# A change to a kernel

A Trainium2 kernel in Tile. Each change is traced through the code before it is run; then its result is given, and at the end why.

## The inputs

From the reference program:

~~~python
D_MODEL = 1024
BATCH = 1
SEQ = 1024
DEPTH = 1
HEAD_DIM = 64
A_HEADS = D_MODEL // 4 // HEAD_DIM
A_QK_DIM = HEAD_DIM // 2
B_HEADS = D_MODEL // 2 // HEAD_DIM
C_HEADS = D_MODEL // 4 // HEAD_DIM
C_PAIRS = ((128, 1), (512, 4), (2048, 16))
C_GROUPS = len(C_PAIRS)
A_W = A_HEADS * HEAD_DIM
B_W = B_HEADS * HEAD_DIM
C_W = C_HEADS * HEAD_DIM
MIX_W = A_W + B_W + C_W
A_OFF = 0
B_OFF = A_OFF + 3 * A_W
F_OFF = B_OFF + 3 * B_W
C_OFF = F_OFF + B_HEADS
N_IN = C_OFF + 3 * C_GROUPS * C_W
D_FF = 4 * D_MODEL
N_BUCKETS = 32
MAX_DISTANCE = 2048
N_BIAS_HEADS = A_HEADS + C_GROUPS * C_HEADS
Q_BLOCK = 128
NORM_EPS = 1e-6
NEG_INF = -1e30
kernel_name = "hybrid_diff_fox_dilated_trunk"
_drawn_inputs = setup_inputs
def setup_inputs(seed: int = 0) -> dict:
    key = jax.random.key(seed)
    ks = jax.random.split(key, 16)
    L, D = DEPTH, D_MODEL
    def nrm(k, shape, s):
        return jax.random.normal(k, shape, jnp.float32) * s
    return {
        'x': nrm(ks[0], (BATCH, SEQ, D), 1.0),
        'norm1_g': 1.0 + nrm(ks[1], (L, D), 0.02),
        'w_in': nrm(ks[2], (L, D, N_IN), D ** -0.5),
        'b_f': 2.0 + nrm(ks[3], (L, B_HEADS), 0.1),
        'lam_q1': nrm(ks[4], (L, A_QK_DIM), 0.1),
        'lam_k1': nrm(ks[5], (L, A_QK_DIM), 0.1),
        'lam_q2': nrm(ks[6], (L, A_QK_DIM), 0.1),
        'lam_k2': nrm(ks[7], (L, A_QK_DIM), 0.1),
        'diff_norm_g': 1.0 + nrm(ks[8], (L, HEAD_DIM), 0.02),
        'w_o': nrm(ks[9], (L, MIX_W, D), MIX_W ** -0.5),
        'norm2_g': 1.0 + nrm(ks[10], (L, D), 0.02),
        'w_1': nrm(ks[11], (L, D, D_FF), D ** -0.5),
        'w_2': nrm(ks[12], (L, D_FF, D), D_FF ** -0.5),
        'rel_bias': nrm(ks[13], (N_BUCKETS, N_BIAS_HEADS), 0.5),
        'final_g': 1.0 + nrm(ks[14], (D,), 0.02),
    }
def setup_inputs(seed=0):
    import zlib
    import numpy as np
    out = dict(_drawn_inputs(seed))
    spreads = {}
    factors = {'norm1_g': 3.124,
     'b_f': 2.948,
     'lam_q1': 2.78,
     'lam_k1': 3.419,
     'lam_q2': 6.747,
     'lam_k2': 6.459,
     'diff_norm_g': 7.68,
     'norm2_g': 3.423,
     'final_g': 2.9}
    for name, (base, spread) in spreads.items():
        noise = np.random.default_rng([zlib.crc32(name.encode()), seed]).standard_normal(out[name].shape)
        drawn = base * np.exp(spread * noise) if base else spread * noise
        out[name] = jnp.asarray(drawn.astype(out[name].dtype))
    for name, factor in factors.items():
        out[name] = (out[name] * factor).astype(out[name].dtype)
    return out
~~~

## The kernel

This version passes the check below. Parts that the changes do not touch are left out, as marked.

~~~python
import math
from contextlib import ExitStack
import numpy as np
import concourse.bass as bass
import concourse.tile as tile
from concourse import bass_utils, mybir
from concourse._compat import with_exitstack
F32 = mybir.dt.float32
F32R = mybir.dt.float32r
AF = mybir.ActivationFunctionType
ALU = mybir.AluOpType
PSUM = bass.MemoryType.PSUM
DRAM = bass.MemoryType.DRAM
P = 128
S = 1024
DM = 1024
DFF = 4096
NB = 8
# ... lines 19 to 25 stand in the diff
C_OFF = 2312
DILS = (1, 4, 16)
VA = 1151
VC = 383
VG3 = 127
VOFF = (VA, VA + VC, VA + 2 * VC)
VL = VA + 2 * VC + VG3
def _bucket(dist):
    d = np.maximum(dist, 0)
    df = np.maximum(d, 1).astype(np.float32)
    large = 16 + (np.log(df / np.float32(16)) / np.float32(math.log(2048 / 16))
                  * np.float32(16)).astype(np.int32)
    return np.where(d < 16, d, np.minimum(large, 31))
def _onehot():
# ... lines 40 to 44 left out
    j = 1023 - np.arange(VA)
    put(0, VA, j, j >= 0, 1)
    j = 255 - np.arange(VC)
    for g in range(2):
        put(VOFF[g], VC, j, (j >= 0) & (j <= 128), DILS[g])
    j = 63 - np.arange(VG3)
    put(VOFF[2], VG3, j, j >= 0, DILS[2])
    return oh
def dap(ap, offset, dims):
    return bass.AP(tensor=ap.tensor, offset=ap.offset + offset, ap=dims)
@with_exitstack
def trunk_kernel(ctx, tc, x, norm1_g, w_in, b_f, lam_q1, lam_k1, lam_q2, lam_k2,
                 diff_norm_g, w_o, norm2_g, w_1, w_2, rel_bias, final_g, onehot, out):
    nc = tc.nc
    V, G, A, T = nc.vector, nc.gpsimd, nc.scalar, nc.tensor
    dma = nc.sync.dma_start
# ... lines 61 to 63 left out
    def pool(name, bufs, space=None):
        kw = {} if space is None else dict(space=space)
# ... lines 66 to 76 left out
    ps_d = pool("ps_d", 2, PSUM)
    ps_s = pool("ps_s", 2, PSUM)
    ps_t = pool("ps_t", 2, PSUM)
    ps_o = pool("ps_o", 2, PSUM)
# ... lines 81 to 87 left out
    def qtile(shape, dt, name):
        return qp.tile(shape, dt, tag="q", name=name)
    def wtile(shape, dt, name):
        return wp.tile(shape, dt, tag="w", name=name)
    def rtile(shape, name):
        return rp.tile(shape, F32, tag="r", name=name)
    def vtile(shape, dt, name):
        return vp.tile(shape, dt, tag="v", name=name)
    def ttile(shape, name):
        return tp.tile(shape, F32, tag="t", name=name)
    def stile(shape, name, bufs=None):
        kw = {} if bufs is None else dict(bufs=bufs)
        return sp.tile(shape, F32, tag=name, name=name, **kw)
    state = {}
    ident = const.tile([P, P], F32, name="ident")
    G.memset(ident, 0.0)
    G.affine_select(out=ident, in_=ident, pattern=[[-1, P]], compare_op=ALU.not_equal,
# ... lines 105 to 107 left out
    above = ttile([P, P], "above")
    G.memset(above, 0.0)
    G.affine_select(out=above, in_=above, pattern=[[-1, P]], compare_op=ALU.is_ge,
                    fill=NEG, base=0, channel_multiplier=1)
# ... lines 112 to 120 left out
        A.activation(junk, src, AF.Square, accum_out=ss)
# ... lines 122 to 133 left out
    def norm_transpose(sb, src, g_bc, dst, name):
        xh = ptile([P, DM], F32, name)
        y = row_rstd(src, xh)
        V.scalar_tensor_tensor(xh, src, y, g_bc, op0=ALU.mult, op1=ALU.mult)
        half, c0 = sb // 4, (sb % 4) * P
        for q in range(2):
            pt = ps_t.tile([P, 512], F32, tag="t", name="pt")
            for k in range(4):
                kk = 4 * q + k
                T.transpose(pt[:, k * P:(k + 1) * P], xh[:, kk * P:(kk + 1) * P], ident)
            for k2 in range(2):
                src_ps = pt[:, k2 * 256:(k2 + 1) * 256].rearrange("p (k s) -> p k s", k=2)
                hi = dst[0][half][2 * q + k2][:, :, c0:c0 + P]
                lo = dst[1][half][2 * q + k2][:, :, c0:c0 + P]
                A.activation(hi, src_ps, AF.Copy)
# ... lines 149 to 154 left out
    for sb in range(NB):
        xt = vtile([P, DM], F32, "xt")
        dma(xt, x[sb * P:(sb + 1) * P, :])
        norm_transpose(sb, xt, g1_bc, hT, "xh")
    rb = const.tile([33, 16], F32, name="rb")
    G.memset(rb[32:33, :], NEG)
    nc.scalar.dma_start(rb[0:32, :], rel_bias)
    vec_d = dp.tile([16, VL], F32, name="vec_d")
    for c in range(4):
        n = min(512, VL - 512 * c)
        oh = qtile([33, 512], F32, "oh")
        nc.scalar.dma_start(oh[:, :n], onehot[:, 512 * c:512 * c + n])
        pv = ps_o.tile([P, 512], F32, tag="o", name="pv")
        T.matmul(pv[:16, :n], rb, oh[:, :n], start=True, stop=True)
        vs = qtile([16, 512], F32, "vs")
# ... lines 170 to 172 left out
    for off, n, r0, rows in ((0, VA, 0, P), (VOFF[0], VC, 4, P), (VOFF[1], VC, 8, P),
                             (VOFF[2], VG3, 12, 64)):
        t = dp.tile([rows, 4, n], F32, name=f"rep{r0}")
        nc.scalar.dma_start(t[:, :, :], dap(vec_d[:, :], r0 * VL + off,
                                            [[0, rows], [VL, 4], [1, n]]))
        rep.append(t)
    def toeplitz(dst, r, h, n, rows, width):
        a = rep[r][:, :, :]
        nc.scalar.dma_start(dst, dap(a, h * n + rows - 1, [[4 * n - 1, rows], [1, width]]))
    lams = ttile([P, 6, 32], "lams")
    for i, v in enumerate((lam_q1, lam_k1, lam_q2, lam_k2)):
        nc.scalar.dma_start(lams[:, i, :], dap(v, 0, [[0, P], [1, 32]]))
    lam_init = 0.8 - 0.6 * math.exp(-0.3 * 0)
    ldot = const.tile([P, 2], F32, name="ldot")
    for i in range(2):
        V.tensor_tensor_reduce(out=lams[:, 4 + i, :], in0=lams[:, 2 * i, :], in1=lams[:, 2 * i + 1, :],
                               scale=1.0, scalar=0.0, op0=ALU.mult, op1=ALU.add,
                               accum_out=ldot[:, i:i + 1])
    lexp = const.tile([P, 2], F32, name="lexp")
    A.activation(lexp, ldot, AF.Exp)
    nlam = const.tile([P, 1], F32, name="nlam")
    V.tensor_tensor(nlam, lexp[:, 0:1], lexp[:, 1:2], op=ALU.subtract)
    V.tensor_scalar(nlam, nlam, lam_init, -1.0, op0=ALU.add, op1=ALU.mult)
    dg2 = const.tile([P, 1], F32, name="dg2")
    for hh in range(2):
        nc.scalar.dma_start(dg2[hh * 64:(hh + 1) * 64, :], dap(diff_norm_g, 0, [[1, 64], [1, 1]]))
    bf_bc = const.tile([P, 8], F32, name="bf_bc")
    nc.scalar.dma_start(bf_bc, dap(b_f, 0, [[0, P], [1, 8]]))
    mix_d = dp.tile([768, S], F32, name="mix_d")
    mx = [[None] * 4, [None] * 4]
    def load_split(src_rows, shape, name):
        raw = rtile(shape, "raw")
        dma(raw, src_rows)
        wh = wtile(shape, F32R, name + "h")
        wl = wtile(shape, F32R, name + "l")
        A.activation(wh, raw, AF.Copy)
        G.tensor_tensor(wl, raw, wh.bitcast(F32), op=ALU.subtract)
        return wh, wl
    def proj_T(c0, evac):
        wh, wl = load_split(w_in[:, c0:c0 + P].rearrange("(k p) n -> p k n", p=P), [P, 8, P], "wq")
        for half in range(2):
            ps = ps_d.tile([P, 512], F32, tag="d", name="psd")
            for k in range(8):
                hh = hT[0][half][k // 2][:, k % 2, :]
                hl = hT[1][half][k // 2][:, k % 2, :]
# ... lines 218 to 225 stand in the diff
        for kh in range(2):
            rows = w_in[kh * 512:(kh + 1) * 512, c0:c0 + nv].rearrange("(k p) n -> p k n", p=P)
            ws.append(load_split(rows, [P, 4, nv], "wv"))
        vt = [[], []]
        per = 1 if nf else 2
        for sb in range(NB):
            half, s0 = sb // 4, (sb % 4) * P
            if sb % 4 == 0:
                for p in range(2):
                    vt[p].append(vtile([P, 4, 256], F32R, "vt"))
            if sb % per == 0:
                ps = ps_d.tile([P, 512], F32, tag="d", name="psd")
            dst = ps[:, (sb % per) * 256:(sb % per) * 256 + nv]
            for k in range(8):
                wh, wl = ws[k // 4]
                hh = hT[0][half][k // 2][:, k % 2, s0:s0 + P]
                hl = hT[1][half][k // 2][:, k % 2, s0:s0 + P]
# ... lines 243 to 248 stand in the diff
                    o = vt[p][half][:, b0:b0 + per, :].rearrange("p s (h t d) -> p s h t d", h=2, t=2)
                    i = ps[:, :per * 256].rearrange("p (s h d) -> p s h d", s=per, d=64)
                    i = i[:, :, 2 * p:2 * p + 2, :]
                    A.activation(o[:, :, :, 0, :], i, AF.Copy)
                    V.tensor_tensor(o[:, :, :, 1, :], i, o[:, :, :, 0, :].bitcast(F32),
# ... lines 254 to 260 stand in the diff
        lo = utile([P, S], F32R, "alo")
        def evac(ps, half):
            cs = slice(half * 512, (half + 1) * 512)
            A.activation(hi[:, cs], ps, AF.Copy, scale=scale)
            V.scalar_tensor_tensor(lo[:, cs], ps, scale, hi[:, cs].bitcast(F32),
                                   op0=ALU.mult, op1=ALU.subtract)
        yield from proj_T(c0, evac)
        dma(dst[0], hi.bitcast(F32))
        dma(dst[1], lo.bitcast(F32))
    def stack_A(src, u, swap):
        st = utile([P, S], F32R, "sa")
        base = 32 * u * S
        for r in range(2):
            dims = [[0, 2], [S, 32], [1, S]] if not swap else [[P * S, 2], [S, 32], [1, S]]
            dma(st[64 * r:64 * r + 64, :].bitcast(F32),
                dap(src, base + (0 if swap else r * P * S), dims))
        return st
# ... lines 278 to 284 left out
    def stack_q(c0, dil):
        qs = [utile([P, S], F32R, "qs") for _ in range(2)]
        def evac(ps, half):
            for hh in range(2):
                own, oth = slice(hh * 64, hh * 64 + 64), slice(64 - hh * 64, 128 - hh * 64)
                i, o = permuted(ps[own, :], qs[hh][own, :], half, dil)
                A.activation(o, i, AF.Copy, scale=0.125)
                i, o2 = permuted(ps[own, :], qs[hh][oth, :], half, dil)
                V.scalar_tensor_tensor(o2, i, 0.125, o.bitcast(F32), op0=ALU.mult, op1=ALU.subtract)
        yield from proj_T(c0, evac)
        return qs
    def stack_k(c0, dil):
        kh = [utile([P, S], F32R, "kh") for _ in range(2)]
        kl = utile([P, S], F32R, "kl")
        def evac(ps, half):
            for hh in range(2):
                own = slice(hh * 64, hh * 64 + 64)
                i, o = permuted(ps[own, :], kh[hh][own, :], half, dil)
                A.activation(o, i, AF.Copy)
                i, o2 = permuted(ps[own, :], kl[own, :], half, dil)
                V.tensor_tensor(o2, i, o.bitcast(F32), op=ALU.subtract)
        yield from proj_T(c0, evac)
        for hh, t in enumerate(kh):
            own, oth = slice(hh * 64, hh * 64 + 64), slice(64 - hh * 64, 128 - hh * 64)
            dma(t[oth, :].bitcast(F32), t[own, :].bitcast(F32))
        return kh, kl
    def qk_mats(qs, kh, kl, hh, cols):
        own = slice(hh * 64, hh * 64 + 64)
        return [(qs[hh][:, cols], kh[hh]), (qs[hh][own, cols], kl[own, :])]
    def transposed(blocks):
        n = P * len(blocks)
        pt = ps_t.tile([P, 512], F32, tag="t", name="pt")
        for i, b in enumerate(blocks):
            T.transpose(pt[:, i * P:(i + 1) * P], b, ident)
        hi = qtile([P, 512], F32R, "pTh")
        lo = qtile([P, 512], F32R, "pTl")
        A.activation(hi[:, :n], pt[:, :n], AF.Copy)
        V.tensor_tensor(lo[:, :n], pt[:, :n], hi[:, :n].bitcast(F32), op=ALU.subtract)
        return hi, lo
    def prow(wq):
        return qtile([P, 512], F32, "prow") if wq <= 512 else ptile([P, S], F32, "prow")
    def out_sum(po, n, dst, view=lambda a: a):
        u = stile([64, 256], "u", 2)
        A.activation(u[:, :n], po[64:128, :n], AF.Copy)
        V.tensor_tensor(dst, view(po[0:64, :n]), view(u[:, :n]), op=ALU.add)
    def pv_block(po, cols, vt, kb, h, pT, c0, n, first, last):
        lhs = vt[kb // 4][:, kb % 4, h * P:(h + 1) * P]
        for part in range(2):
            T.matmul(po[:, cols:cols + n], lhs, pT[part][:, c0:c0 + n],
# ... lines 334 to 353 stand in the diff
            s = ps_s.tile([P, 512], F32, tag="s", name="s")
            diag = mask and 512 * ch + n == wq
            for i, (q, k) in enumerate(mats):
                T.matmul(s[:, :n], q, k[:, 512 * ch:512 * ch + n],
                         start=(i == 0), stop=(not diag and i == len(mats) - 1))
            if diag:
                T.matmul(s[:, n - P:n], ident_r, above_r, start=False, stop=True)
            V.tensor_tensor_reduce(out=pt[:, 512 * ch:512 * ch + n], in0=s[:, :n],
# ... lines 362 to 367 stand in the diff
    half_ones = const.tile([P, P], F32, name="half_ones")
    G.memset(half_ones, 0.0)
    for hh in range(2):
        G.memset(half_ones[hh * 64:(hh + 1) * 64, hh * 64:(hh + 1) * 64], 1.0 / 64)
    aqk_d = dp.tile([2, 2, 2, P, S], F32, name="aqk_d")
    def project_A(p):
        yield from proj_A(A_OFF + p * P, 32 ** -0.5, aqk_d[0, p])
        yield from proj_A(A_OFF + 256 + p * P, 1.0, aqk_d[1, p])
    def stacks_A(h):
        return [[stack_A(aqk_d[i, h // 2], 2 * (h % 2) + c, i == 1) for c in range(2)]
                for i in range(2)]
# ... lines 379 to 390 stand in the diff
                acc = stile([P, 2, 3], "acc", 6)
# ... lines 392 to 399 stand in the diff
                V.tensor_tensor(r[:, 1:2], r[:, 1:2], nlam, op=ALU.mult)
                G.tensor_scalar(ps[1][:, :wq], ps[1][:, :wq], r[:, 1:2], 1.0,
                                op0=ALU.mult, op1=ALU.mult)
# ... lines 403 to 412 stand in the diff
        G.tensor_tensor(w, oa, oa, op=ALU.mult)
        for half in range(2):
            cs = slice(half * 512, (half + 1) * 512)
            pm = ps_s.tile([P, 512], F32, tag="s", name="s")
            T.matmul(pm, half_ones, w[:, cs], start=True, stop=True)
            V.tensor_scalar(t[:, cs], pm, EPS, None, op0=ALU.add)
        A.activation(y, t, AF.Ln)
        A.activation(y, y, AF.Exp, scale=-0.5)
        G.tensor_tensor(w, y, y, op=ALU.mult)
        V.tensor_tensor(w, w, t, op=ALU.mult)
        V.tensor_scalar(w, w, -0.5, 1.5, op0=ALU.mult, op1=ALU.add)
        G.tensor_tensor(y, y, w, op=ALU.mult)
        V.tensor_tensor(oa, oa, y, op=ALU.mult)
        V.tensor_scalar(oa, oa, dg2, 1.0 - lam_init, op0=ALU.mult, op1=ALU.mult)
        dma(mix_d[p * P:(p + 1) * P, :], oa)
    oc_d = dp.tile([3, 2, P, S], F32, name="oc_d")
    st_d = dp.tile([3, 2, 4, S], F32, name="st_d")
    co_d = dp.tile([3, 4, S], F32, name="co_d")
    def project_C(g, p):
        qs = yield from stack_q(C_OFF + g * 256 + p * P, DILS[g])
        kh, kl = yield from stack_k(C_OFF + 768 + g * 256 + p * P, DILS[g])
        return qs, kh, kl
    def values_C(g):
        vn = yield from proj_v(C_OFF + 1536 + g * 256, 0)
        if g == 0:
            return vn
        vt = []
        for p in range(2):
            v_d = dp.tile([S, 256], F32, name=f"v_d{g}{p}")
            for half in range(2):
                dma(v_d[half * 512:(half + 1) * 512, :].rearrange("(s p) n -> p s n", p=P),
                    vn[p][half].bitcast(F32))
            vt.append(v_d)
        return vt
    def reload_C(g, v_d):
        vt = []
        for u in range(2):
            t = vtile([P, 4, 256], F32R, "vp")
            if g == 1:
                for r in range(2):
                    dma(t[:, 2 * r:2 * r + 2, :].bitcast(F32),
                        dap(v_d[:, :], (2 * u + r) * 256, [[4 * 256, P], [512 * 256, 2], [1, 256]]))
            else:
                for c in range(2):
                    dma(t[c * 64:(c + 1) * 64].bitcast(F32),
                        dap(v_d[:, :], (8 * u + c) * 256, [[16 * 256, 64], [2 * 256, 4], [1, 256]]))
            vt.append(t)
# ... lines 460 to 535 stand in the diff
        sr = stile([32, P], "sr", 1)
        A.activation(sr, pst[:32, :P], AF.Copy)
        for t in range(2):
            dma(st_d[g, t, 2 * p:2 * p + 2, :].rearrange("h (b q) -> (h b) q", q=P),
                sr[16 * t:16 * t + 16, :])
    def combine_C(p):
        cm = qtile([16, 4, 128], F32, "cm")
        cs = qtile([16, 4, 128], F32, "cs")
        ce = qtile([16, 4, 128], F32, "ce")
        nat = [[None] * 3 for _ in range(2)]
        for g in range(3):
            for t, tile_ in ((0, cm), (1, cs)):
# ... lines 548 to 550 left out
                for hd in range(2):
                    base = st_d[g, t, 2 * p + hd:2 * p + hd + 1, :]
                    if g == 0:
                        dma(d[8 * hd:8 * hd + 8, :], dap(base, 0, [[128, 8], [1, 128]]))
                    else:
                        dma(d[8 * hd:8 * hd + 8, :].rearrange("p (r j) -> p r j", r=dl),
                            dap(base, 0, [[nj, 8], [S // dl, dl], [1, nj]]))
# ... lines 558 to 564 left out
        V.tensor_tensor(view(1, nmin), nat[0][0], nat[0][1], op=ALU.min)
        V.tensor_tensor(view(2, nmin), view(2, nmin), nat[0][2], op=ALU.min)
        for g in range(3):
            e = ce[:, g, :]
            V.tensor_tensor(view(g, e), nat[0][g], view(g, nmin), op=ALU.subtract)
            A.activation(e, e, AF.Exp, scale=-1.0)
            if g == 0:
                V.tensor_tensor(view(g, tot), view(g, e), nat[1][g], op=ALU.mult)
            else:
                V.tensor_tensor(view(g, tmp), view(g, e), nat[1][g], op=ALU.mult)
                V.tensor_tensor(tot, tot, tmp, op=ALU.add)
        V.reciprocal(tmp, tot)
        for g in range(3):
            V.tensor_tensor(ce[:, g, :], ce[:, g, :], tmp, op=ALU.mult)
            dma(co_d[g, 2 * p:2 * p + 2].rearrange("h (q n) -> (h q) n", n=128), ce[:, g, :])
        acc = None
        for g in range(3):
            oc = ttile([P, S], "oc2")
            dma(oc, oc_d[g, p])
            cb = ttile([P, S], "cb")
            for hh in range(2):
                dma(cb[hh * 64:(hh + 1) * 64, :],
                    dap(co_d[g, 2 * p + hh], 0, [[0, 64], [1, S]]))
            if g == 0:
                V.tensor_tensor(oc, oc, cb, op=ALU.mult)
                acc = oc
            else:
                G.tensor_tensor(oc, oc, cb, op=ALU.mult)
                V.tensor_tensor(acc, acc, oc, op=ALU.add)
        for half in range(2):
            if p == 0:
                mx[half][3] = tuple(htile([P, 2, 512], F32R, "mxc") for _ in range(2))
            hi, lo = (t[:, p, :] for t in mx[half][3])
            src = acc[:, half * 512:(half + 1) * 512]
            A.activation(hi, src, AF.Copy)
            V.tensor_tensor(lo, src, hi.bitcast(F32), op=ALU.subtract)
    cum = const.tile([P, NB, 8], F32, name="cum")
# ... lines 602 to 608 stand in the diff
        V.tensor_scalar(t[1], t[0], 1.0, None, op0=ALU.add)
        V.tensor_scalar(t[2], t[1], -1.0, None, op0=ALU.add)
        V.tensor_tensor(t[2], t[0], t[2], op=ALU.subtract)
        V.reciprocal(t[3], t[1])
        V.tensor_tensor(t[2], t[2], t[3], op=ALU.mult)
        A.activation(t[1], t[1], AF.Ln)
        V.tensor_tensor(t[1], t[1], t[2], op=ALU.add)
        V.scalar_tensor_tensor(t[0], f, 0.0, t[1], op0=ALU.min, op1=ALU.subtract)
        lf = t[0].rearrange("p (b h) -> p b h", h=8)
        pre = t[3].rearrange("p (b h) -> p b h", h=8)
        V.memset(pre[:, 0, :], 0.0)
        for b in range(1, NB):
            V.tensor_tensor(pre[:, b, :], pre[:, b - 1, :], lf[:, b - 1, :], op=ALU.add)
        tri = lx[:, 256:512].rearrange("p (t q) -> p t q", t=2)
# ... lines 623 to 633 stand in the diff
        dma(ncum_d[:, :], nr)
    def project_B(p):
        qs = yield from stack_q(B_OFF + p * P, 1)
        kh, kl = yield from stack_k(B_OFF + 512 + p * P, 1)
# ... lines 638 to 669 stand in the diff
    def prepare(u):
        kind, g, p = u
        if kind == "A":
            if p == 0:
                state["va"] = yield from proj_v(A_OFF + 512, 0)
                yield from project_A(0)
            qk = stacks_A(p)
            if p == 1:
                yield from project_A(1)
            return qk, state["va"]
        if kind == "C":
            if p == 0:
                state["v"] = yield from values_C(g)
            qk = yield from project_C(g, p)
            v = state["v"][p]
            return qk, (v if g == 0 else reload_C(g, v))
        if p == 2:
            fl = stile([P, NB, 8], "fl", 1)
            state["v"] = yield from proj_v(B_OFF + 1024 + 256, 8, fl)
            decay_B(fl)
        if p == 0:
# ... lines 691 to 723 stand in the diff
        raw = rtile([P, DM], "raw")
        dma(raw, w_o[m * P:(m + 1) * P, :])
        wh = utile([P, DM], F32R, "woh")
        A.activation(wh, raw, AF.Copy)
        wl = (ptile if m < 4 else wtile if m < 6 else utile)([P, DM], F32R, "wol")
        G.tensor_tensor(wl, raw, wh.bitcast(F32), op=ALU.subtract)
        return wh, wl
    wo = [None] * 8
    def mixed(half, mp):
        raw = htile([P, 2, 512], F32, "mxr")
        dma(raw, mix_d[2 * mp * P:(2 * mp + 2) * P, half * 512:(half + 1) * 512]
# ... lines 735 to 737 left out
        A.activation(hi, raw, AF.Copy)
        V.tensor_tensor(lo, raw, hi.bitcast(F32), op=ALU.subtract)
        mx[half][mp] = (hi, lo)
    xa = []
    def out_proj(sb, ms):
        half, s0 = sb // 4, (sb % 4) * P
        for dh in range(2):
            cs = slice(dh * 512, (dh + 1) * 512)
            ps = ps_d.tile([P, 512], F32, tag="d", name="psd")
            for m in ms:
                hi, lo = mx[half][m // 2]
                hi, lo = hi[:, m % 2, s0:s0 + P], lo[:, m % 2, s0:s0 + P]
                T.matmul(ps, hi, wo[m][0][:, cs], start=(m == ms[0]), stop=False)
                T.matmul(ps, hi, wo[m][1][:, cs], start=False, stop=False)
                T.matmul(ps, lo, wo[m][0][:, cs], start=False, stop=(m == ms[-1]))
            V.tensor_tensor(xa[sb][:, cs], xa[sb][:, cs], ps, op=ALU.add)
# ... lines 754 to 756 left out
    for half in range(2):
        for mp in range(3):
            mixed(half, mp)
    for sb in range(NB):
        xt = vtile([P, DM], F32, "xa") if sb < 6 else ttile([P, DM], "xa")
        dma(xt, x[sb * P:(sb + 1) * P, :])
        xa.append(xt)
# ... lines 764 to 767 left out
    for sb in range(NB):
        out_proj(sb, (6, 7))
        half = sb // 4
# ... lines 771 to 778 left out
    for c in range(NCH):
        us = []
        for f in range(NF):
# ... lines 782 to 784 left out
            uh = utile([P, S], F32R, "uh")
            ul = utile([P, S], F32R, "ul")
            tmp = utile([P, S], F32, "ut")
            for half in range(2):
                cs = slice(half * 512, (half + 1) * 512)
                ps = ps_d.tile([P, 512], F32, tag="d", name="psd")
                for k in range(8):
                    hh = h2[0][half][k // 2][:, k % 2, :]
                    hl = h2[1][half][k // 2][:, k % 2, :]
                    T.matmul(ps, wh[:, k, :], hh, start=(k == 0), stop=False)
                    T.matmul(ps, wh[:, k, :], hl, start=False, stop=False)
                    T.matmul(ps, wl[:, k, :], hh, start=False, stop=(k == 7))
                A.activation(tmp[:, cs], ps, AF.Relu)
                V.tensor_tensor(tmp[:, cs], tmp[:, cs], tmp[:, cs], op=ALU.mult)
                A.activation(uh[:, cs], tmp[:, cs], AF.Copy)
                V.tensor_tensor(ul[:, cs], tmp[:, cs], uh[:, cs].bitcast(F32), op=ALU.subtract)
            us.append((uh, ul))
        w2s = []
        for f in range(NF):
            ft = c * NF + f
            raw = rtile([P, DM], "raw")
            dma(raw, w_2[ft * P:(ft + 1) * P, :])
# ... lines 807 to 816 left out
        for sb in range(NB):
            ss = slice(sb * P, (sb + 1) * P)
            for dh in range(2):
                cs = slice(dh * 512, (dh + 1) * 512)
                ps = ps_d.tile([P, 512], F32, tag="d", name="psd")
# ... lines 822 to 833 left out
def kernel(**inputs):
# ... lines 835 to 841 left out
    for name in _INS + ['onehot']:
        a = _onehot() if name == 'onehot' else _np.ascontiguousarray(inputs[name])
        arrays[f"in_{name}_dram"] = a
        args.append(nc.dram_tensor(f"in_{name}_dram", a.shape, _mybir.dt.from_np(a.dtype), kind="ExternalInput").ap())
    for i, (shape, dtype) in enumerate(_OUTS):
        dt = _mybir.dt.from_np(_np.dtype(dtype))
        args.append(nc.dram_tensor(f"out_{i}_dram", shape, dt, kind="ExternalOutput").ap())
# ... lines 849 to 853 left out
~~~

## The check

Each version is built for the chip and then run in the instruction-level simulator with its race detector on. The run must end, and the outputs must be finite and agree with the reference within bounds. A version can fail by a data race, a semaphore race, a deadlock, NaN or inf, wrong values, a read of memory that it has not written, or a refusal by the build. The simulator fills memory that was never written with NaN and refuses most reads of bytes that still belong to an earlier tile. Tile gives a tile its slot at its first write; tiles of one tag take their slots in the order in which the code first writes them, while other ready work may be reordered; a deadlock over slots is found when the kernel is built. The race detector takes semaphore waits and drains, with what follows from them, as order. Queue order serves between TensorE's matmuls and transposes, except in the row-tile case below; on another engine it does not order a compute instruction's write after an earlier compute instruction's read, whatever the distance. It also counts as data races, when nothing orders them, two engines on one PSUM bank and 32-partition quadrant, reads included; two matmuls from different row tiles of one tiling mode into one bank and quadrant; and two Pool instructions in which different Q7 cores both read or both write the same 16 partitions, the cores being counted from each operand's start partition. A wait on an engine's compute instruction covers its earlier compute instructions. Most reads of SBUF or PSUM bytes last written under another tensor's name are refused, padding included.

## Change 1, to the kernel above

~~~diff
--- before.py
+++ after.py
@@ -19,7 +19,7 @@
 NEG = -1e30
 EPS = 1e-6
 BIG = 3e38
-PACE = 0.9
+PACE = {"A": 0.5, "B": 0.7, "C": 2.0}
 A_OFF = 0
 B_OFF = 768
 F_OFF = 2304
@@ -218,8 +218,10 @@
                 T.matmul(ps, wh[:, k, :], hh, start=(k == 0), stop=False)
                 T.matmul(ps, wh[:, k, :], hl, start=False, stop=False)
                 T.matmul(ps, wl[:, k, :], hh, start=False, stop=(k == 7))
-            evac(ps, half)
-            yield 5.2
+                if k % 2:
+                    if k == 7:
+                        evac(ps, half)
+                    yield 1.3
     def proj_v(c0, nf, f_out=None):
         nv = 256 + nf
         ws = []
@@ -243,6 +245,8 @@
                 T.matmul(dst, hh, wh[:, k % 4, :], start=(k == 0), stop=False)
                 T.matmul(dst, hh, wl[:, k % 4, :], start=False, stop=False)
                 T.matmul(dst, hl, wh[:, k % 4, :], start=False, stop=(k == 7))
+                if k == 3:
+                    yield 1.3
             if sb % per == per - 1:
                 b0 = sb % 4 - (per - 1)
                 for p in range(2):
@@ -254,7 +258,7 @@
                                     op=ALU.subtract)
                 if nf:
                     V.tensor_tensor(f_out[:, sb, :], ps[:, 256:264], bf_bc, op=ALU.add)
-                yield 2.6 * per
+            yield 1.3
         return vt
     def proj_A(c0, scale, dst):
         hi = utile([P, S], F32R, "ahi")
@@ -334,20 +338,27 @@
                      start=(first and part == 0), stop=(last and part == 1))
     def causal_pv(ip, rows, vt, h, dst):
         po = ps_o.tile([P, 512], F32, tag="o", name="po")
-        for m in range(ip + 1):
-            last = m == ip
+        def turn(m):
             k0, k1 = 2 * m * P, (2 * m + 1) * P
             blocks = [rows[0][:, k0:k0 + P], rows[1][:, k0:k0 + P]]
-            if not last:
+            if m < ip:
                 blocks.append(rows[0][:, k1:k1 + P])
             blocks.append(rows[1][:, k1:k1 + P])
-            pT = transposed(blocks)
+            return transposed(blocks)
+        nxt = turn(0)
+        yield
+        for m in range(ip + 1):
+            pT = nxt
+            if m < ip:
+                nxt = turn(m + 1)
+                yield
             pv_block(po, 0, vt, 2 * m, h, pT, 0, 256, m == 0, False)
-            if last:
+            if m == ip:
                 pv_block(po, P, vt, 2 * m + 1, h, pT, 256, P, False, True)
             else:
                 pv_block(po, 0, vt, 2 * m + 1, h, pT, 256, 256, False, False)
         out_sum(po, 256, dst)
+        yield
     def softmax_row(pt, mats, table, wq, acc, mask=False):
         for ch in range((wq + 511) // 512):
             n = min(512, wq - 512 * ch)
@@ -362,6 +373,7 @@
                                    in1=table[:, 512 * ch:512 * ch + n], scale=-1.0,
                                    scalar=BIG if ch == 0 else acc[:, ch - 1:ch],
                                    op0=ALU.add, op1=ALU.min, accum_out=acc[:, ch:ch + 1])
+            yield
         nch = (wq + 511) // 512
         A.activation(pt[:, :wq], pt[:, :wq], AF.Exp, bias=acc[:, nch - 1:nch], scale=-1.0,
                      accum_out=acc[:, 2:3])
@@ -379,12 +391,13 @@
     def attend_A(h, qk, vt):
         qs, ks = qk
         p, hh = h // 2, h % 2
-        if hh == 0:
-            state["oa"] = ttile([P, S], "oa")
-        oa = state["oa"]
-        tab = ttile([P, S], "tab")
-        toeplitz(tab, 0, h, VA, P, S)
-        for ip in range(4):
+        box = {}
+        def before(ip):
+            if ip == 0:
+                if hh == 0:
+                    state["oa"] = ttile([P, S], "oa")
+                box["tab"] = ttile([P, S], "tab")
+                toeplitz(box["tab"], 0, h, VA, P, S)
             rows = []
             for qi in (2 * ip, 2 * ip + 1):
                 wq = (qi + 1) * P
@@ -392,8 +405,8 @@
                 ps = []
                 for c in range(2):
                     pt = prow(wq)
-                    softmax_row(pt, [(qs[c][:, qi * P:(qi + 1) * P], ks[c])],
-                                tab[:, 896 - P * qi:], wq, acc[:, c, :])
+                    yield from softmax_row(pt, [(qs[c][:, qi * P:(qi + 1) * P], ks[c])],
+                                           box["tab"][:, 896 - P * qi:], wq, acc[:, c, :])
                     ps.append(pt)
                 r = stile([P, 2], "rec", 6)
                 V.reciprocal(r, acc[:, :, 2])
@@ -403,10 +416,16 @@
                 V.scalar_tensor_tensor(ps[0][:, :wq], ps[0][:, :wq], r[:, 0:1], ps[1][:, :wq],
                                        op0=ALU.mult, op1=ALU.add)
                 rows.append(ps[0])
-            causal_pv(ip, rows, vt[p], hh, oa[hh * 64:(hh + 1) * 64, ip * 256:(ip + 1) * 256])
-            yield 2.0 + 1.4 * ip
-        if hh == 0:
-            return
+            return rows
+        def after(ip, rows):
+            oa = state["oa"]
+            yield from causal_pv(ip, rows, vt[p], hh,
+                                 oa[hh * 64:(hh + 1) * 64, ip * 256:(ip + 1) * 256])
+            if ip == 3 and hh == 1:
+                norm_A(p, oa)
+        for ip in range(4):
+            yield (lambda ip=ip: before(ip)), (lambda rows, ip=ip: after(ip, rows))
+    def norm_A(p, oa):
         t = ptile([P, S], F32, "nat")
         y = ptile([P, S], F32, "nay")
         w = ptile([P, S], F32, "naw")
@@ -460,76 +479,94 @@
         return vt
     def attend_C(g, p, qk, vt):
         qs, kh, kl = qk
-        oc = ttile([P, S], "oc")
-        st = stile([P, 2, 2, NB], "st", 2)
-        tab = ttile([P, 2, 256], "tabc")
-        for hh in range(2):
-            h = 2 * p + hh
-            if g < 2:
-                toeplitz(tab[:, hh, :], 1 + g, h, VC, P, 256)
-            else:
-                for c in range(2):
-                    G.memset(tab[c * 64:(c + 1) * 64, hh, (1 - c) * 64:(2 - c) * 64], NEG)
-                    toeplitz(tab[c * 64:(c + 1) * 64, hh, c * 64:(c + 1) * 64], 3, h, VG3, 64, 64)
+        box = {}
+        def setup():
+            box["oc"] = ttile([P, S], "oc")
+            box["st"] = stile([P, 2, 2, NB], "st", 2)
+            tab = box["tab"] = ttile([P, 2, 256], "tabc")
+            for hh in range(2):
+                h = 2 * p + hh
+                if g < 2:
+                    toeplitz(tab[:, hh, :], 1 + g, h, VC, P, 256)
+                else:
+                    for c in range(2):
+                        G.memset(tab[c * 64:(c + 1) * 64, hh, (1 - c) * 64:(2 - c) * 64], NEG)
+                        toeplitz(tab[c * 64:(c + 1) * 64, hh, c * 64:(c + 1) * 64], 3, h, VG3, 64, 64)
         def block(s, qi, k0, nk, hh):
             for i, (q, k) in enumerate(qk_mats(qs, kh, kl, hh, slice(qi * P, (qi + 1) * P))):
                 T.matmul(s, q, k[:, k0:k0 + nk], start=(i == 0), stop=(i == 1))
         def soft(s, pt, qi, nk, t0, hh):
+            st = box["st"]
             nm = st[:, 0, hh, qi:qi + 1]
-            V.tensor_tensor_reduce(out=pt, in0=s, in1=tab[:, hh, t0:t0 + nk], scale=-1.0,
+            V.tensor_tensor_reduce(out=pt, in0=s, in1=box["tab"][:, hh, t0:t0 + nk], scale=-1.0,
                                    scalar=BIG, op0=ALU.add, op1=ALU.min, accum_out=nm)
             A.activation(pt, pt, AF.Exp, bias=nm, scale=-1.0, accum_out=st[:, 1, hh, qi:qi + 1])
+        def before(hh, ip):
+            if hh == 0 and ip == 0:
+                setup()
+            if g < 2:
+                pt = qtile([P, 2, 256], F32, "prow")
+                s = ps_s.tile([P, 512], F32, tag="s", name="s")
+                spec = []
+                for j in range(2):
+                    qi = 2 * ip + j
+                    nk = 256 if (j == 1 or (g == 0 and ip > 0)) else P
+                    spec.append((qi, j, nk, (qi + 1) * P - nk, 256 - nk))
+                for qi, j, nk, k0, t0 in spec:
+                    block(s[:, j * 256 + t0:(j + 1) * 256], qi, k0, nk, hh)
+                for qi, j, nk, k0, t0 in spec:
+                    soft(s[:, j * 256 + t0:(j + 1) * 256], pt[:, j, t0:], qi, nk, t0, hh)
+            else:
+                pt = qtile([P, 4, P], F32, "prow")
+                s = ps_s.tile([P, 512], F32, tag="s", name="s")
+                for j in range(4):
+                    block(s[:, j * P:(j + 1) * P], 4 * ip + j, (4 * ip + j) * P, P, hh)
+                for j in range(4):
+                    soft(s[:, j * P:(j + 1) * P], pt[:, j, :], 4 * ip + j, P, 0, hh)
+            yield
+            return pt
+        def after(hh, ip, pt):
+            orow = box["oc"][hh * 64:(hh + 1) * 64, :]
+            if g < 2:
+                prev = g == 0 and ip > 0
+                p0, p1 = pt[:, 0, :], pt[:, 1, :]
+                blocks = [p0[:, P:256], p1[:, 0:P], p1[:, P:256]]
+                if prev:
+                    blocks.append(p0[:, 0:P])
+                pT = transposed(blocks)
+                yield
+                po = ps_o.tile([P, 512], F32, tag="o", name="po")
+                pv_block(po, 0, vt, 2 * ip, hh, pT, 0, 256, True, False)
+                pv_block(po, P, vt, 2 * ip + 1, hh, pT, 256, P, False, not prev)
+                if prev:
+                    pv_block(po, 0, vt, 2 * ip - 1, hh, pT, 384, P, False, True)
+                if g == 0:
+                    dst = orow[:, ip * 256:(ip + 1) * 256]
+                else:
+                    dst = orow.rearrange("p (j r) -> p r j", r=4)[:, ip, :]
+                out_sum(po, 256, dst)
+            else:
+                pT = transposed([pt[:, j, :] for j in range(4)])
+                yield
+                po = ps_o.tile([P, 512], F32, tag="o", name="po")
+                for j in range(4):
+                    pv_block(po, j * P, vt, 4 * ip + j, hh, pT, j * P, P, True, True)
+                for v in range(2):
+                    c0 = 8 * ip + 4 * v
+                    dst = orow.rearrange("p (j r) -> p r j", r=16)[:, c0:c0 + 4, :]
+                    out_sum(po[:, v * 256:(v + 1) * 256], 256, dst,
+                            lambda a: a.rearrange("p (r j) -> p r j", j=64))
+            yield
+            if hh == 1 and ip == n_ip - 1:
+                store_C(g, p, box["oc"], box["st"])
+                if g == 2:
+                    combine_C(p)
+        n_ip = 4 if g < 2 else 2
         for hh in range(2):
-            h = 2 * p + hh
-            orow = oc[hh * 64:(hh + 1) * 64, :]
-            if g < 2:
-                for ip in range(4):
-                    pt = qtile([P, 2, 256], F32, "prow")
-                    s = ps_s.tile([P, 512], F32, tag="s", name="s")
-                    prev = g == 0 and ip > 0
-                    spec = []
-                    for j in range(2):
-                        qi = 2 * ip + j
-                        nk = 256 if (j == 1 or prev) else P
-                        spec.append((qi, j, nk, (qi + 1) * P - nk, 256 - nk))
-                    for qi, j, nk, k0, t0 in spec:
-                        block(s[:, j * 256 + t0:(j + 1) * 256], qi, k0, nk, hh)
-                    for qi, j, nk, k0, t0 in spec:
-                        soft(s[:, j * 256 + t0:(j + 1) * 256], pt[:, j, t0:], qi, nk, t0, hh)
-                    p0, p1 = pt[:, 0, :], pt[:, 1, :]
-                    blocks = [p0[:, P:256], p1[:, 0:P], p1[:, P:256]]
-                    if prev:
-                        blocks.append(p0[:, 0:P])
-                    pT = transposed(blocks)
-                    po = ps_o.tile([P, 512], F32, tag="o", name="po")
-                    pv_block(po, 0, vt, 2 * ip, hh, pT, 0, 256, True, False)
-                    pv_block(po, P, vt, 2 * ip + 1, hh, pT, 256, P, False, not prev)
-                    if prev:
-                        pv_block(po, 0, vt, 2 * ip - 1, hh, pT, 384, P, False, True)
-                    if g == 0:
-                        dst = orow[:, ip * 256:(ip + 1) * 256]
-                    else:
-                        dst = orow.rearrange("p (j r) -> p r j", r=4)[:, ip, :]
-                    out_sum(po, 256, dst)
-                    yield 1.6
-            else:
-                for u in range(2):
-                    pt = qtile([P, 4, P], F32, "prow")
-                    s = ps_s.tile([P, 512], F32, tag="s", name="s")
-                    for j in range(4):
-                        block(s[:, j * P:(j + 1) * P], 4 * u + j, (4 * u + j) * P, P, hh)
-                    for j in range(4):
-                        soft(s[:, j * P:(j + 1) * P], pt[:, j, :], 4 * u + j, P, 0, hh)
-                    pT = transposed([pt[:, j, :] for j in range(4)])
-                    po = ps_o.tile([P, 512], F32, tag="o", name="po")
-                    for j in range(4):
-                        pv_block(po, j * P, vt, 4 * u + j, hh, pT, j * P, P, True, True)
-                    for v in range(2):
-                        c0 = 8 * u + 4 * v
-                        dst = orow.rearrange("p (j r) -> p r j", r=16)[:, c0:c0 + 4, :]
-                        out_sum(po[:, v * 256:(v + 1) * 256], 256, dst,
-                                lambda a: a.rearrange("p (r j) -> p r j", j=64))
-                    yield 2.0
+            for ip in range(n_ip):
+                yield ((lambda hh=hh, ip=ip: before(hh, ip)),
+                       (lambda pt, hh=hh, ip=ip: after(hh, ip, pt)))
+    def store_C(g, p, oc, st):
         dma(oc_d[g, p], oc)
         pst = ps_t.tile([P, 512], F32, tag="t", name="pt")
         T.transpose(pst[:32, :P], st.rearrange("p t h b -> p (t h b)"), ident)
@@ -602,7 +639,7 @@
     ncum_d = dp.tile([64, P], F32, name="ncum_d")
     def decay_B(fl):
         f = fl.rearrange("p b h -> p (b h)")
-        lx = ttile([P, 1024], "lx")
+        lx = rtile([P, 1024], "lx")
         t = [lx[:, 64 * i:64 * (i + 1)] for i in range(4)]
         V.scalar_tensor_tensor(t[0], f, -1.0, f, op0=ALU.mult, op1=ALU.max)
         A.activation(t[0], t[0], AF.Exp, scale=-1.0)
@@ -623,11 +660,11 @@
         G.memset(tri, 1.0)
         G.affine_select(out=tri[:, 0, :], in_=tri[:, 0, :], pattern=[[1, P]], compare_op=ALU.is_ge,
                         fill=0.0, base=0, channel_multiplier=-1)
-        pc = ps_o.tile([P, 512], F32, tag="o", name="po")
+        pc = ps_d.tile([P, 512], F32, tag="d", name="psd")
         T.matmul(pc[:, :64], tri[:, 0, :], t[0], start=True, stop=False)
         T.matmul(pc[:, :64], tri[:, 1, :], t[3], start=False, stop=True)
         V.tensor_copy(cum.rearrange("p b h -> p (b h)"), pc[:, :64])
-        pt = ps_t.tile([P, 512], F32, tag="t", name="pt")
+        pt = ps_d.tile([P, 512], F32, tag="d", name="psd")
         T.transpose(pt[:64, :P], cum.rearrange("p b h -> p (b h)"), ident)
         nr = lx[0:64, 512:640]
         A.activation(nr, pt[:64, :P], AF.Copy, scale=-1.0)
@@ -638,32 +675,43 @@
         return qs, kh, kl
     def attend_B(p, qk, vt):
         qs, kh, kl = qk
-        ob = ttile([P, S], "ob")
+        box = {}
+        def before(hh, ip):
+            h = 2 * p + hh
+            if ip == 0:
+                if hh == 0:
+                    box["ob"] = ttile([P, S], "ob")
+                nck = box["nck"] = ttile([P, S], "nck")
+                dma(nck.rearrange("p (b q) -> p b q", q=P),
+                    dap(ncum_d[:, :], h * P, [[0, P], [8 * P, NB], [1, P]]))
+            nck = box["nck"]
+            rows = []
+            wd, c0 = (2 * ip + 2) * P, 2 * ip * P
+            dec = ttile([P, S], "dec")
+            ref = stile([P, 1], "ref", 3)
+            V.tensor_scalar(ref, nck[:, c0:c0 + 1], -1.0, None, op0=ALU.mult)
+            G.tensor_scalar(dec[:, :wd], nck[:, :wd], ref, 1.0, op0=ALU.add, op1=ALU.mult)
+            for qi in (2 * ip, 2 * ip + 1):
+                wq = (qi + 1) * P
+                acc = stile([P, 3], "accb", 6)
+                pt = prow(wq)
+                yield from softmax_row(pt, qk_mats(qs, kh, kl, hh, slice(qi * P, (qi + 1) * P)),
+                                       dec, wq, acc, mask=True)
+                r = stile([P, 1], "recb", 6)
+                V.reciprocal(r, acc[:, 2:3])
+                G.tensor_scalar(pt[:, :wq], pt[:, :wq], r, 1.0, op0=ALU.mult, op1=ALU.mult)
+                rows.append(pt)
+            return rows
+        def after(hh, ip, rows):
+            h, ob = 2 * p + hh, box["ob"]
+            orow = ob[hh * 64:(hh + 1) * 64, :]
+            yield from causal_pv(ip, rows, vt[p % 2], hh, orow[:, ip * 256:(ip + 1) * 256])
+            if ip == 3:
+                dma(mix_d[256 + h * 64:256 + (h + 1) * 64, :], orow)
         for hh in range(2):
-            h = 2 * p + hh
-            nck = ttile([P, S], "nck")
-            dma(nck.rearrange("p (b q) -> p b q", q=P),
-                dap(ncum_d[:, :], h * P, [[0, P], [8 * P, NB], [1, P]]))
             for ip in range(4):
-                rows = []
-                wd, c0 = (2 * ip + 2) * P, 2 * ip * P
-                dec = ttile([P, S], "dec")
-                ref = stile([P, 1], "ref", 3)
-                V.tensor_scalar(ref, nck[:, c0:c0 + 1], -1.0, None, op0=ALU.mult)
-                G.tensor_scalar(dec[:, :wd], nck[:, :wd], ref, 1.0, op0=ALU.add, op1=ALU.mult)
-                for qi in (2 * ip, 2 * ip + 1):
-                    wq = (qi + 1) * P
-                    acc = stile([P, 3], "accb", 6)
-                    pt = prow(wq)
-                    softmax_row(pt, qk_mats(qs, kh, kl, hh, slice(qi * P, (qi + 1) * P)),
-                                dec, wq, acc, mask=True)
-                    r = stile([P, 1], "recb", 6)
-                    V.reciprocal(r, acc[:, 2:3])
-                    G.tensor_scalar(pt[:, :wq], pt[:, :wq], r, 1.0, op0=ALU.mult, op1=ALU.mult)
-                    rows.append(pt)
-                causal_pv(ip, rows, vt[p % 2], hh, ob[hh * 64:(hh + 1) * 64, ip * 256:(ip + 1) * 256])
-                yield 2.0 + 1.4 * ip
-            dma(mix_d[256 + h * 64:256 + (h + 1) * 64, :], ob[hh * 64:(hh + 1) * 64, :])
+                yield ((lambda hh=hh, ip=ip: before(hh, ip)),
+                       (lambda rows, hh=hh, ip=ip: after(hh, ip, rows)))
     sched = [("A", 0, h) for h in range(4)]
     sched += [("B", 0, p) for p in (2, 3, 0, 1)]
     sched += [("C", g, p) for g in range(3) for p in range(2)]
@@ -691,33 +739,44 @@
             state["v"] = yield from proj_v(B_OFF + 1024, 0)
         v = state["v"]
         return (yield from project_B(p)), v
-    def attend(u, qk, v):
-        kind, g, p = u
-        if kind == "A":
-            yield from attend_A(p, qk, v)
-        elif kind == "B":
-            yield from attend_B(p, qk, v)
-        else:
-            yield from attend_C(g, p, qk, v)
-            if g == 2:
-                combine_C(p)
+    def tasks():
+        for i, (kind, g, p) in enumerate(sched):
+            while len(ready) <= i:
+                next(dense)
+            if kind == "A":
+                gen = attend_A(p, *ready[i])
+            elif kind == "B":
+                gen = attend_B(p, *ready[i])
+            else:
+                gen = attend_C(g, p, *ready[i])
+            for before, after in gen:
+                yield PACE[kind], before, after
     ready = []
+    due = [0.0]
     def dense_stream():
         for u in sched:
             ready.append((yield from prepare(u)))
-    dense = dense_stream()
-    due = 0.0
-    for i, u in enumerate(sched):
-        while len(ready) <= i:
-            due -= next(dense, 0.0)
-        due = max(due, 0.0) if i == 0 else due
-        for w in attend(u, *ready[i]):
-            due += PACE * w
-            while due > 0:
+    def paced(gen, w):
+        while True:
+            try:
+                next(gen)
+            except StopIteration as e:
+                return e.value
+            due[0] += w
+            while due[0] > 0:
                 d = next(dense, None)
                 if d is None:
+                    due[0] = 0.0
                     break
-                due -= d
+                due[0] -= d
+    dense = dense_stream()
+    late = None
+    for w, before, after in tasks():
+        val = paced(before(), w)
+        if late is not None:
+            paced(late[1], late[0])
+        late = (w, after(val))
+    paced(late[1], late[0])
     for _ in dense:
         pass
     def wo_tiles(m):
~~~

### Trace

1. The diff in order.
 - `PACE` becomes a dict, used only by `tasks`.
 - `proj_T` yields 1.3 after k = 1, 3, 5, 7, with `evac` at k = 7 (tag "d" of `ps_d`, two slots).
 - `proj_v` yields at k == 3 and after each `sb`.
 - `causal_pv` becomes a generator that builds the transpose for m+1 before the PV matmuls of m (`ps_t`, `ps_o`, tag "q").
 - `softmax_row` yields per chunk.
 - `attend_A`, `attend_C` and `attend_B` are split into `before`/`after` pairs; `norm_A` and `store_C` are cut out.
 - `decay_B` takes `lx` from tag "r" and its two PSUM tiles from `ps_d`.
 - The driver runs `before` of a task, then `after` of the previous task, with the dense stream advanced at yields.

2. `proj_T`. Trips per half: k = 0 has `start=(k == 0)`; k = 1 yields; k = 7 has stop and then `if k == 7: evac(ps, half)`. The group stays open across three yields. Can another matmul clear its written-bits meanwhile? The attention side writes tags "s", "t" and "o", and `ps_d` belongs to the dense generator alone during this phase. Two live PSUM tiles never share a bank, so no `start` reaches this one.

3. `proj_v`, per = 2. `sb` 0 fills columns 0 to 255 and closes at k = 7; `sb` 1 starts on columns 256 to 511 and clears the bank's bits, not its data. The Trainium skill's PSUM page states that `first_mm` clears bits only, and group 0 no longer accumulates. The extra yields do not change this order, because one generator emits it all.

4. `decay_B`. `lx` is [P, 1024] F32, 4096 bytes, in tag "r" where `raw` is 4096 bytes or, for nv = 264, 4224. `pc` and `pt` come from `ps_d` after `proj_v` has returned, so the last projection tile has been evacuated by emitted code. `pc` is read by `V.tensor_copy`, `pt` by an ACT copy: PSUM to SBUF, legal. Every byte read of `pc` is columns 0 to 63, written by two matmuls. This hunk closes.

5. `causal_pv`. For ip = 0: `nxt = turn(0)` with m == ip gives three blocks, then PV with columns 0..255 and 256..383. For ip = 1: `turn(0)` gives four blocks, `turn(1)` is emitted before PV of m = 0, then `turn(1)` is consumed. For ip = 3 at most two pT pairs are live. `ps_t` has two slots, each freed by the ACT and Vector copies. `po` gets its first write at `pv_block`, and no other "o" tile is emitted inside the generator. The PSUM order is sound.

6. Tag "q" under the one-task lag. Can slots deadlock? At A, ip 0 to 1: the two rows of ip 0 live on, rows of ip 1 peak at 1 + 2, total 5; then 2 + 2 rows plus one pT pair is 6. The bufs of that pool are in left-out lines 66 to 76, so the sum cannot be compared. In tag "p", ip 2 to 3 gives 2 + 1 + 2 = 5 simultaneous tiles at full overlap, but the transposes that free the ip 2 rows depend on no later "p" tile and may be reordered forward, so there is no cycle there.

7. Driver order. `val = paced(before(), w)` runs task n; then `paced(late[1], late[0])` runs `after` of task n-1; then `late = (w, after(val))` only creates a generator. A generator's body does not run until its first `next`. So the body of `after` for task n-1 begins after `before` of task n has ended. Names that `after` looks up must therefore survive `before` of the next task.

8. `attend_B` and `attend_C` under that rule. `box` is a fresh dict per call. In B, `box["ob"]` is set once, at hh 0, ip 0; `box["nck"]` is replaced at hh 1, ip 0, but only `before` reads it, and `before` runs are in order. In C, `box["oc"]`, `box["st"]` and `box["tab"]` are set once, and `store_C(g, p, box["oc"], box["st"])` reads the closure of its own call. "st" has two slots, and the next unit's `st` plus the late one is two. These lookups hold.

9. `attend_A` does not use `box` for its output. `before` has `if hh == 0: state["oa"] = ttile([P, S], "oa")` at ip == 0, and `after` starts with `oa = state["oa"]`. Does the shared name survive the lag? Tasks run by hand, with h = 0..3:
 - h0 ip0 `before`: state["oa"] = OA0. Then h0 ip1 `before`, h0 ip0 `after` writes OA0[0:64, 0:256].
 - h1 ip0 `before`: hh = 1, no new tile. h0 ip3 `after` writes OA0[0:64, 768:1024].
 - h1 ip3 `before`, then h1 ip2 `after` writes OA0[64:128, 512:768].
 - h2 ip0 `before`: hh = 0, ip = 0, so state["oa"] = OA1.
 - Then h1 ip3 `after` starts: `oa = state["oa"]` is OA1, not OA0.

10. Consequence. That `after` passes `oa[64:128, 768:1024]` of OA1 to `causal_pv`, whose `out_sum` makes the first write of OA1, which takes a slot there. With ip == 3 and hh == 1 it calls `norm_A(0, OA1)`. Its line `G.tensor_tensor(w, oa, oa, op=ALU.mult)` reads all [128, 1024] of OA1. Written bytes are partitions 64 to 127, columns 768 to 1023: one eighth of the tile. Could an earlier line have written the rest? h2 ip0 `before` writes `box["tab"]`, rows, `acc` and `r`, never OA1; h2's first `after` is emitted only one task later, after `norm_A(0, ...)`. Its later write of OA1 cannot move ahead of this read, which is traced first and tracked as a dependency. Seven eighths of the read therefore hit bytes never written under this tile's name, either an earlier "t" tile's bytes or untouched memory.

11. No schedule avoids this, since it is fixed by the emitted order at trace time. The same swap leaves OA0 without its last block and without normalization, but the unwritten read comes before any comparison of outputs.

12. Weighing. Projection, PSUM, `decay_B`, B and C close on the printed lines. A slot shortage in "q" is possible but rests on unseen pool sizes. The read of an almost unwritten OA1 by `norm_A` is certain on every schedule. The expected first failure is a read of memory not written by that tile, refused by the simulator.

Verdict before the run: it reads memory that it has not written, or goes out of bounds (chance of passing: 3 in 100).

### Result

The version read memory that it had not written, or went out of bounds.

~~~text
RuntimeError: Attempt to read data for sbuf tensor oa_1799 (id: 255) accessed memory that's potentially conflicting with
  - tab_868 (line 97, id: 126)
~~~

## Trying a fix

Steps 9 and 10 found this. The refused `oa_1799` is OA1, the tile of heads 2 and 3 that `norm_A(0, OA1)` reads almost unwritten; `tab_868` is the earlier tile whose bytes remain there. Each head must bind its own output tile before the next pair replaces it.

~~~diff
--- before.py
+++ after.py
@@ -397,4 +397,5 @@
                 if hh == 0:
                     state["oa"] = ttile([P, S], "oa")
+                box["oa"] = state["oa"]
                 box["tab"] = ttile([P, S], "tab")
                 toeplitz(box["tab"], 0, h, VA, P, S)
@@ -419,5 +420,5 @@
             return rows
         def after(ip, rows):
-            oa = state["oa"]
+            oa = box["oa"]
             yield from causal_pv(ip, rows, vt[p], hh,
                                  oa[hh * 64:(hh + 1) * 64, ip * 256:(ip + 1) * 256])
~~~

Head 1 copies OA0 into its own `box` at ip 0, before head 2 replaces `state["oa"]`, so its delayed ip 3 block and `norm_A` both use a fully written OA0. OA0 now lives past the first write of head 2's `tab`, one more overlap in tag "t". The failing version was built without a slot deadlock, and this adds no tile. A race or value fault hidden behind the refusal remains the main risk. Chance of passing: 80 in 100.

The patched version passed the check.

The run confirms that binding the tile per head removes the refusal and that no slot deadlock follows; the patched version was not run on a chip. It cures the fault: `before` fixes the tile while `state["oa"]` still belongs to its own pair. Neither hunk was tested alone. The lag, the yields and the split stay, so nothing of the change is given up, and no other printed place needs the same mend.

## Why change 1 failed

A name that a delayed half looks up keeps its meaning only while no later first half rebinds it. The rule comes from the new driver, which starts the body of `after` for one task once `before` of the next has ended.

In the original kernel `oa = state["oa"]` was bound inside `attend_A` before its loop, and the norm ran before the next head started.

By the code a chip would be harmed: outside the last 256 columns of head 1, `mix_d` rows 0 to 127 would be computed from stale bytes, so all of head 0 and at least three quarters of head 1 would be lost (not run).

The trace in hindsight. Steps 9 and 10 decided it: the hand-run from head 1, ip 3 to head 2, ip 0, and the count of one eighth written, which recounts correctly. The message bears out the older "t" bytes foreseen in step 10.

Step 6 rested on left-out lines for the size of tag "q", and on an argument about reordering for tag "p". The failing version reached the simulator and the patched version, differing only in where the tile is bound, ran to the end, so neither slot doubt is a build deadlock. The missing last block and missing norm of the first tile, named in step 11, come from the same late lookup; by its lines the patched version has neither.

To carry over. When a loop is software-pipelined so that one unit's second half runs after the next unit's first half, check every name the second half looks up late: if the next first half rebinds a shared key, the tile written and read is the wrong one.
